# A change to a kernel

A Trainium2 kernel in raw Bass. Each change is traced through the code before it is run; then its result is given, and at the end why.

## The inputs

From the reference program:

~~~python
D_MODEL = 1024
BATCH = 1
SEQ = 512
DEPTH = 1
HEAD_DIM = 64
N_BRANCHES = 4
BRANCH_WIDTH = D_MODEL // 4
A_HEADS = BRANCH_WIDTH // HEAD_DIM
A_PATTERNS = ((128, 1), (512, 4), (2048, 16))
A_BLOCK = 128
B_HEADS = BRANCH_WIDTH // HEAD_DIM
B_LATENT = D_MODEL // 16
IDX_HEADS = 8
IDX_DIM = 32
TOPK_MAX = 256
TOPK_DIV = 4
Q_BLOCK = 128
C_HEADS = 4
C_KEY_DIM = 32
C_VAL_DIM = BRANCH_WIDTH // C_HEADS
C_GATE_RANK = 16
C_GATE_TAU = 16.0
C_CHUNK = 64
D_HEADS = 4
D_HEAD_SIZE = BRANCH_WIDTH // D_HEADS
D_DECAY_RANK = 16
D_ICLR_RANK = 16
D_GATE_RANK = 32
D_GN_EPS = 64e-5
D_IN_WIDTH = 3 * BRANCH_WIDTH + D_DECAY_RANK + D_ICLR_RANK + D_GATE_RANK
RPB_BUCKETS = 32
RPB_MAX_DIST = 2048
RPB_HEADS = A_HEADS + B_HEADS
MOE_GROUPS = 4
MOE_PER_GROUP = 8
MOE_EXPERTS = MOE_GROUPS * MOE_PER_GROUP
MOE_TOPK = 2
MOE_HIDDEN = 256
DN_ALPHA = (2 * DEPTH) ** 0.25
DN_BETA = (8 * DEPTH) ** -0.25
LN_EPS = 1e-5
IN_WIDTH = sum(w for _, w in IN_SPLITS)
DEPTH_2 = 2
GRID_W = 64
def setup_inputs(seed=0):
    out = dict(first_inputs(seed))
    for name, value in second_inputs(seed + 1).items():
        if name != "x":
            out[name + "_2"] = value
    return out
def setup_inputs(seed=0):
    import zlib
    import numpy as np
    out = dict(_drawn_inputs(seed))
    spreads = {}
    factors = {'b_kv_gain': 3.473,
     'c_norm_gain': 3.212,
     'd_w2': 3.517,
     'd_a0': 3.596,
     'd_k_k': 8.0,
     'd_k_a': 3.297,
     'd_gn_w': 4.162,
     'd_gn_b': 8.0,
     'router_g_bias': 6.278,
     'router_e_bias': 6.493,
     'norm_mem_g_2': 8.0,
     'ret_norm_g_2': 6.73,
     'pool_scale_2': 4.256,
     'na_q_norm_g_2': 8.0,
     'na_k_norm_g_2': 8.0,
     'na_rpb_2': 56.615,
     'mem_q_norm_g_2': 8.0,
     'mem_k_norm_g_2': 8.0,
     'norm_ffn_g_2': 2.965}
    for name, (base, spread) in spreads.items():
        noise = np.random.default_rng([zlib.crc32(name.encode()), seed]).standard_normal(out[name].shape)
        drawn = base * np.exp(spread * noise) if base else spread * noise
        out[name] = __import__('jax').numpy.asarray(drawn.astype(out[name].dtype))
    for name, factor in factors.items():
        out[name] = (out[name] * factor).astype(out[name].dtype)
    return out
~~~

## The kernel

This version passes the check below. Parts that the changes do not touch are left out, as marked.

~~~python
import math
from contextlib import ExitStack, contextmanager
import numpy as np
import concourse.bass as bass
from concourse import mybir
F32 = mybir.dt.float32
F32R = mybir.dt.float32r
ALU = mybir.AluOpType
ACT = mybir.ActivationFunctionType
AX = mybir.AxisListType
SEQ, D, FF, LAYERS, EXPERTS = 512, 1024, 2816, 2, 32
KT = D // 128
CHUNK = 2048
SLOTS = 2
ALPHA = 2.0 ** 0.25
# ... lines 16 to 27 left out
CONSTS = 0
# ... lines 29 to 37 left out
T1_TILES = 21
T2 = dict(rq=0, rk=2, rg=4, pv=6, nq=8, nk=10, mq=12)
T2_TILES = 14
class Kernel:
    def __init__(self, nc, dram):
        self.nc, self.dram, self.tensors = nc, dram, 0
# ... lines 44 to 50 left out
class Stream:
    def __init__(self, nc, ctx, dram):
        self.dram = dram
# ... lines 54 to 56 left out
        self.zero = ctx.enter_context(nc.sbuf_tensor("w_zero", [128, 1], F32))
        self.loaded = [ctx.enter_context(nc.semaphore(f"w_loaded{s}")) for s in range(SLOTS)]
        self.rounded = ctx.enter_context(nc.semaphore("w_rounded"))
# ... lines 60 to 71 left out
    def load(self, sp, upto=None):
# ... lines 73 to 78 left out
    def divide(self, pool):
        for c in range(self.n_split, self.to_split):
# ... lines 81 to 84 left out
            pool.tensor_tensor(self.hi[:, s, :], self.raw[:, s, :], self.zero[:, 0:1].to_broadcast([128, CHUNK]),
                               ALU.add).then_inc(self.rounded, 1)
            pool.wait_ge(self.rounded, self.turn + (c + 1))
            pool.tensor_tensor(self.lo[:, s, :], self.raw[:, s, :], self.hi[:, s, :].bitcast(F32),
                               ALU.subtract).then_inc(self.split, 1)
# ... lines 90 to 105 left out
        self.released(pe.matmul(out, hi, moving[0], start=start, stop=False))
        pe.matmul(out, hi, moving[1], start=False, stop=False)
        return pe.matmul(out, lo, moving[0], start=False, stop=stop)
# ... lines 109 to 116 left out
def stage(k, *names):
    nc = k.nc
    with ExitStack() as ctx:
        sems = [ctx.enter_context(nc.semaphore(n)) for n in names]
        with nc.Block(no_gpsimd_drain=True) as block:
            yield (block, *sems)
        for s in sems:
            nc.sync.sem_clear(s)
        nc.all_engine_barrier()
@contextmanager
def memory(k, **shapes):
    with ExitStack() as ctx:
        out = []
        for name, shape in shapes.items():
            dt = F32
            if shape[0] == "r":
                dt, shape = F32R, shape[1:]
            k.tensors += 1
            out.append(ctx.enter_context(k.nc.sbuf_tensor(f"{name}_{k.tensors}", [128, *shape], dt)))
# ... lines 136 to 174 stand in the diff
            for j in range(tiles):
# ... lines 176 to 181 stand in the diff
            for m, (_, width) in enumerate(token_major):
                if m:
                    pe.wait_ge(rows_copied, m)
                for t in range(KT):
                    still = [(moving[0][:, t, 128 * q:128 * q + 128], moving[1][:, t, 128 * q:128 * q + 128])
                             for q in range(nt)]
# ... lines 188 to 195 stand in the diff
            for m, (rows, width) in enumerate(token_major):
                dve.wait_ge(rows_ready, m + 1)
# ... lines 198 to 203 stand in the diff
                nrm_y=(3, n)) as (sq, mu, rstd, cent, y), \
            stage(k, "summed", "mean_ready", "centred", "squared", "square_used", "log_ready", "rstd_ready",
                  "scaled", "rounded", "tile_done", "vector_order", "loads_in") as (
                block, summed, mean_ready, centred, squared, square_used, log_ready, rstd_ready, scaled, rounded,
                tile_done, order, loads_in):
        x = cent if mean else src
        @block.sync
        def _(sp):
            for dst, from_dram in loads:
                sp.dma_start(dst, from_dram).then_inc(loads_in, 16)
# ... lines 214 to 224 left out
        def _(act):
# ... lines 226 to 232 left out
            act.activation(rstd[:, :], k.bank[1][:, 0:n], ACT.Ln, scale=1.0 / D, bias=eps).then_inc(log_ready, 1)
            act.wait_ge(log_ready, 1)
            act.activation(rstd[:, :], rstd[:, :], ACT.Exp, scale=-0.5).then_inc(rstd_ready, 1)
            if hi is not None:
                if loads:
                    act.wait_ge(loads_in, 16 * len(loads))
                for t in range(KT):
                    act.wait_ge(scaled, t + 1)
                    act.activation(hi[:, t, :], y[:, t % 3, :], ACT.Identity, scale=gain(t),
                                   bias=0.0 if bias is None else bias(t)).then_inc(rounded, 1)
        @block.vector
        def _(dve):
            if mean:
# ... lines 246 to 248 left out
                for t in range(KT):
                    dve.tensor_tensor(cent[:, t, :], src[:, t, :], mu[:, :], ALU.subtract).then_inc(centred, 1)
            dve.wait_ge(rstd_ready, 1)
            if loads:
                dve.wait_ge(loads_in, 16 * len(loads))
            for i in range(KT + 1):
# ... lines 255 to 262 left out
                if out is not None:
                    last = dve.tensor_scalar(out[:, t, :], y[:, t % 3, :], gain(t), bias(t), ALU.mult, ALU.add)
                    if hi is not None:
                        last.then_inc(order, 1)
                        dve.wait_ge(order, t + 1)
                        dve.wait_ge(rounded, t + 1)
                        last = dve.tensor_tensor(lo[:, t, :], out[:, t, :], hi[:, t, :].bitcast(F32), ALU.subtract)
                else:
                    dve.wait_ge(rounded, t + 1)
# ... lines 272 to 288 stand in the diff
            @block.tensor
            def _(pe):
                for dt in range(KT):
                    for n in range(4):
                        u = 4 * dt + n
                        if u >= 2:
                            pe.wait_ge(banks_free, u - 1)
# ... lines 296 to 298 left out
                        last.then_inc(gate_ready, 1)
                        if u == 0:
                            pe.wait_ge(branch_split, KT)
                        for c in range(2):
                            last = ws.product(pe, b[:, :], (yh[:, 2 * n + c, :], yl[:, 2 * n + c, :]), c == 0, c == 1)
                        last.then_inc(branch_ready, 1)
            @block.scalar
            def _(act):
                for u in range(4 * KT):
                    act.wait_ge(gate_ready, u + 1)
                    if u >= 2:
                        act.wait_ge(banks_free, u - 1)
                    act.activation(sig[:, u % 2, :], k.bank[2 * (u % 2)][:, :], ACT.Sigmoid).then_inc(
                        sigmoid_ready, 1)
            @block.vector
            def _(dve):
                step = Order(dve, order)
                for t in range(KT):
                    step(dve.tensor_copy(yh[:, t, :], k.yb[:, t, :]))
                    dve.tensor_tensor(yl[:, t, :], k.yb[:, t, :], yh[:, t, :].bitcast(F32), ALU.subtract).then_inc(
                        branch_split, 1)
                for dt in range(KT):
                    for n in range(4):
                        u = 4 * dt + n
                        dve.wait_ge(sigmoid_ready, u + 1)
                        dve.wait_ge(branch_ready, u + 1)
                        dve.tensor_tensor(part[:, 0 if n == 0 else 1, :], sig[:, u % 2, :],
                                          k.bank[2 * (u % 2) + 1][:, :], ALU.mult).then_inc(banks_free, 1)
                        dve.wait_ge(banks_free, u + 1)
# ... lines 328 to 333 left out
    ws = k.ws
# ... lines 335 to 337 left out
        def _(sp):
            ws.load(sp)
        @block.gpsimd
        def _(pool):
            ws.divide(pool)
        @block.tensor
        def _(pe):
            for dt in range(KT):
                if dt >= 2:
                    pe.wait_ge(product_added, dt - 1)
                for t in range(tiles_in):
                    last = ws.product(pe, k.bank[dt % 2][:, :], (hi[:, t, :], lo[:, t, :]), t == 0,
                                      t == tiles_in - 1)
                last.then_inc(product_ready, 1)
        @block.vector
        def _(dve):
            for dt in range(KT):
                dve.wait_ge(product_ready, dt + 1)
                dve.scalar_tensor_tensor(k.res[:, dt, :], k.res[:, dt, :], scale_residual, k.bank[dt % 2][:, :],
                                         ALU.mult, ALU.add).then_inc(product_added, 1)
def attention(k, units, outs, strip_loads=(), strips_per=1):
# ... lines 359 to 365 left out
    with memory(k, att_p=(3, SEQ), att_t=(2, SEQ), att_s=(3, 4)) as (prob, probt, small), \
# ... lines 367 to 375 left out
        def _(sp):
            for s, (dst, src) in enumerate(strip_loads):
                if s >= 2:
                    sp.wait_ge(biased, last_of_strip[s - 2] + 1)
                sp.dma_start(dst, src).then_inc(strip_sem[s % 2], 16)
# ... lines 381 to 410 left out
        def _(act):
            for i in range(n_units + 2):
                if i < n_units:
                    u = units[i]
                    act.wait_ge(biased, i + 1)
                    act.activation(prob[:, i % 3, 0:u["n"]], prob[:, i % 3, 0:u["n"]], ACT.Exp,
                                   bias=small[:, i % 3, 0:1], accum_out=small[:, i % 3, 1:2]).then_inc(exp_ready, 1)
# ... lines 418 to 425 left out
        def _(dve):
            step = Order(dve, order)
            waited = -1
            for i in range(n_units + 1):
                if i < n_units:
# ... lines 431 to 435 left out
                    if u["strip"] is not None and u["strip"] != waited:
# ... lines 437 to 454 left out
                    if last_of_pair[pair] == v and pair >= 1:
                        dve.wait_ge(unit_done, last_of_pair[pair - 1] + 1)
                        dve.tensor_copy(outs[pair - 1], pair_bank(pair - 1)[:, :]).then_inc(pair_copied, 1)
# ... lines 458 to 487 stand in the diff
            stage(k, "squared", "summed", "log_ready", "rstd_ready", "finished", "vector_order") as (
                block, squared, summed, log_ready, rstd_ready, finished, order):
        @block.tensor
        def _(pe):
            for i, job in enumerate(jobs):
                pe.wait_ge(squared, i + 1)
                if i >= 2:
                    pe.wait_ge(log_ready, i - 1)
                pe.matmul(k.bank[i % 2][:, 0:n], blk, sq[:, i % 2, :], start=True, stop=True).then_inc(summed, 1)
        @block.scalar
        def _(act):
            for i in range(len(jobs) + 1):
                if i < len(jobs):
                    if i >= 2:
                        act.wait_ge(summed, i - 1)
                    act.activation(sq[:, i % 2, :], jobs[i]["src"], ACT.Square).then_inc(squared, 1)
                if i >= 1:
# ... lines 505 to 508 left out
                    act.activation(r[:, b, :], k.bank[b][:, 0:n], ACT.Ln, scale=jobs[i - 1]["scale"],
                                   bias=jobs[i - 1]["eps"]).then_inc(log_ready, 1)
# ... lines 511 to 513 left out
        def _(dve):
            step = Order(dve, order)
            for i, job in enumerate(jobs):
                dve.wait_ge(rstd_ready, i + 1)
                job["finish"](dve, step, r[:, i % 2, :]).then_inc(finished, 1)
                dve.wait_ge(finished, i + 1)
# ... lines 520 to 527 left out
        def _(pe):
            for i, (_, srcs) in enumerate(jobs):
                if i >= 2:
                    pe.wait_ge(turned_copied, i - 1)
                for j, s in enumerate(srcs):
                    last = pe.transpose(k.bank[i % 2][:, 128 * j:128 * j + 128], s, const(k, "ident"))
                last.then_inc(turned, 1)
        @block.vector
        def _(dve):
            for i, (out, srcs) in enumerate(jobs):
                dve.wait_ge(turned, i + 1)
                dve.tensor_copy(out, k.bank[i % 2][:, 0:128 * len(srcs)]).then_inc(turned_copied, 1)
def select_keys(k, pj, lowt, select):
    heads, keep = 8, 128
    with memory(k, ix_rel=(2, SEQ), ix_score=(SEQ,), ix_top=(8,)) as (rel, score, top), \
# ... lines 543 to 546 left out
        def _(pe):
            for u, (i, h) in enumerate(units):
                if u >= 2:
                    pe.wait_ge(rel_ready, u - 1)
                rows = slice(32 * (h % 4), 32 * (h % 4) + 32)
                pe.matmul(k.bank[u % 2][:, 0:128 * i + 128],
                          pj[rows, T1["iq"] + h // 4, 128 * i:128 * i + 128],
                          pj[rows, T1["ik"], 0:128 * i + 128], start=True, stop=True).then_inc(score_ready, 1)
        @block.scalar
        def _(act):
            for u, (i, h) in enumerate(units):
                act.wait_ge(score_ready, u + 1)
                if u >= 2:
                    act.wait_ge(rel_used, u - 1)
                n = 128 * i + 128
                act.activation(rel[:, u % 2, 0:n], k.bank[u % 2][:, 0:n], ACT.Relu, scale=32 ** -0.5).then_inc(
                    rel_ready, 1)
# ... lines 564 to 585 left out
def mixers_ab(k, pj, av, bias_dram):
    yb = k.yb
    kv = pj[:, T1["ckv"], :]
    g = k.par1[:, P1["kv_gain"]:P1["kv_gain"] + 1]
    head_norm(k, [dict(src=kv, scale=1.0 / 64, eps=k.eps[:, 1:2], finish=gained(kv, g))])
    with memory(k, low_t=(4, 128), kv_t=(4, 128), strips=(2, STRIP)) as (lowt, kvt, strips):
        tiles = [slice(128 * t, 128 * t + 128) for t in range(4)]
        turn(k, [(lowt[:, :, :], [pj[:, T1["low"], t] for t in tiles]),
# ... lines 594 to 600 stand in the diff
            rows = slice(64 * (h % 2), 64 * (h % 2) + 64)
            loads.append((strips[:, head % 2, :],
                          bass.AP(tensor=bias_dram.tensor, offset=128 * 1024 * head + 127,
                                  ap=[[1023, 128], [1, STRIP]])))
            for i in range(4):
# ... lines 606 to 613 left out
                units.append(dict(q=q, keys=keys, n=n, scale=0.125, strip=head, values=values, pair=2 * b + h // 2,
                                  bias=strips[:, head % 2, 384 - 128 * i:384 - 128 * i + n],
# ... lines 616 to 619 left out
def small_products(k, jobs):
    with stage(k, "product_ready", "product_copied") as (block, product_ready, product_copied):
        @block.tensor
        def _(pe):
            for i, (_, lhs, rhs, _) in enumerate(jobs):
                if i >= 2:
                    pe.wait_ge(product_copied, i - 1)
                pe.matmul(k.bank[i % 2][:, 0:rhs.shape[-1]], lhs, rhs, start=True, stop=True).then_inc(
                    product_ready, 1)
        @block.vector
        def _(dve):
            for i, (out, _, rhs, scale) in enumerate(jobs):
                dve.wait_ge(product_ready, i + 1)
                b = k.bank[i % 2][:, 0:rhs.shape[-1]]
                if scale is None:
                    dve.tensor_copy(out, b).then_inc(product_copied, 1)
                else:
                    dve.tensor_scalar(out, b, scale, None, ALU.mult).then_inc(product_copied, 1)
def mixer_c(k, pj, cv):
# ... lines 639 to 641 left out
    with memory(k, cum=(SEQ,), dec=(8,), e_tmp=(SEQ,), qd=(SEQ,), ki=(SEQ,), ku=(SEQ,), kut=(4, 128), att=(4, 4, 128),
                st=(8, 256)) as (cum, dec, tmp, qd, ki, ku, kut, att, st):
        with stage(k, "gate_ready", "abs_ready", "exp_ready", "log_ready", "cum_ready", "decays_ready",
# ... lines 645 to 647 left out
            def _(pe):
                pe.matmul(k.bank[0][:, :], k.mats1[96:112, 0:128], pj[96:112, T1["low"], :], start=True,
                          stop=True).then_inc(gate_ready, 1)
# ... lines 651 to 737 left out
        def _(act):
            for p in range(2):
                g = pj[:, T1["cg"] + p, :]
                act.activation(g, g, ACT.Silu).then_inc(silu_ready, 1)
# ... lines 742 to 749 left out
def mixer_d(k, pj, av, cv):
# ... lines 751 to 764 left out
    with memory(k, tl=(SEQ,), zs=(2, 4)) as (tl, zs):
        with stage(k, "vector_order") as (block, order):
            @block.vector
            def _(dve):
                step = Order(dve, order)
                for j, t in enumerate([R, R + 1, K_, K_ + 1, V, V + 1, T1["low"]]):
                    z = pj[:, t, :]
                    step(dve.tensor_tensor(sh[:, 1:SEQ], z[:, 0:SEQ - 1], z[:, 1:SEQ], ALU.subtract))
                    step(dve.tensor_scalar(sh[:, 0:1], z[:, 0:1], -1.0, None, ALU.mult))
                    step(dve.scalar_tensor_tensor(z, sh, p1("mu", j), z, ALU.mult, ALU.add))
# ... lines 775 to 787 left out
            def _(pe):
                pe.wait_ge(inner_ready, 3)
                for m, rows in enumerate((slice(0, 16), slice(32, 48), slice(64, 96))):
                    for p in range(2):
                        pe.matmul(k.bank[2 * m + p][:, :], k.mats1[rows, 128 * p:128 * p + 128], tl[rows, :],
                                  start=True, stop=True).then_inc(low_ready, 1)
# ... lines 794 to 812 left out
            def _(pe):
                for p in range(2):
                    pe.matmul(k.bank[2 + p][:, :], const(k, "blk64"), bonus[p], start=True, stop=True)
                for p in range(2):
                    pe.wait_ge(squared, p + 1)
                    pe.matmul(k.bank[p][:, :], const(k, "blk64"), (tl[:, :], sh)[p], start=True, stop=True).then_inc(
                        summed, 1)
# ... lines 820 to 864 left out
        tiles = [slice(128 * t, 128 * t + 128) for t in range(4)]
        jobs = []
        for dst, src in ((vt, [pj[:, V + p, :] for p in range(2)]), (btt, bt), (ktt, [kt[:, 0, :], kt[:, 1, :]])):
# ... lines 868 to 877 left out
            def _(pe):
                for p in range(2):
                    pe.matmul(k.bank[p][:, :], const(k, "blk64"), y[p], start=True, stop=True).then_inc(
                        mean_ready, 1)
            @block.vector
            def _(dve):
                step = Order(dve, order)
                for p in range(2):
                    dve.wait_ge(mean_ready, p + 1)
                    step(dve.scalar_tensor_tensor(y[p], k.bank[p][:, :], -1.0 / 64, y[p], ALU.mult, ALU.add))
# ... lines 888 to 899 left out
    rows = [slice(64 * (h % 2), 64 * (h % 2) + 64) for h in range(4)]
# ... lines 901 to 907 left out
    before = lambda c, n: SETS * (c // 2) + n
    with memory(k, d_own=(9, SEQ), d_r=(2, 256), d_u=(2, 256), d_z=(2, 64)) as (own, rr_all, uu_all, z), \
            stage(k, "even_products", "odd_products", "even_evacuated", "odd_evacuated", "vector_order") as (
                block, even_products, odd_products, even_evacuated, odd_evacuated, order):
        tiles = free + [own[:, 0, :]]
# ... lines 913 to 1082 left out
def route(k, gate_dram):
    ws = k.ws
    ws.plan(8)
    bias = k.mats1[:, 512:548]
    four = lambda name: const(k, name).rearrange("p (q e) -> p q e", q=4)
    with memory(k, lg=(4, 128), pick=(4, 4), m=(4, 8), le=(4, 32), hot=(4, 32), hot2=(4, 32), gate=(4, 32),
                wide=(4, 32), gate_t=(512,)) as (lg, pick, m, le, hot, hot2, gate, wide, gate_t), \
# ... lines 1090 to 1094 left out
        def _(sp):
            ws.load(sp)
            sp.wait_ge(turned_copied, 1)
            sp.dma_start(gate_dram, gate_t[0:32, :]).then_inc(stored, 16)
            sp.wait_ge(stored, 16)
        @block.gpsimd
        def _(pool):
            ws.divide(pool)
# ... lines 1103 to 1113 left out
        def _(act):
            act.wait_ge(best_ready, 1)
            act.activation(m[:, :, 4:8], lg[:, :, 0:4], ACT.Exp).then_inc(exp_ready, 1)
            act.wait_ge(best_ready, 2)
            act.activation(m[:, :, 3:4], m[:, :, 3:4], ACT.Exp).then_inc(exp_ready, 1)
# ... lines 1119 to 1161 left out
def experts(k, gate_dram):
    ws = k.ws
# ... lines 1164 to 1166 left out
    with memory(k, hh=("r", 8, SEQ), hl=("r", 8, SEQ), gates=(4, SEQ), silu=(2, SEQ), mid=(2, SEQ)) as (
# ... lines 1168 to 1173 left out
        def _(sp):
            with sp.Fori(0, turns) as i:
                row = gate_dram[i, :].partition_broadcast(128).rearrange("p (e t) -> p e t", e=4)
# ... lines 1177 to 1183 left out
        def _(pool):
            with pool.Fori(0, turns) as i:
                ws.turn = i * per
                ws.n_split, ws.to_split = c0 + 1, c0 + 1 + per
                ws.divide(pool)
# ... lines 1189 to 1210 left out
        def _(act):
            with act.Fori(0, turns) as i:
                for u in range(8):
                    act.wait_ge(gate_ready, i * 8 + (u + 1))
                    act.activation(silu[:, u % 2, :], k.bank[2 * (u % 2)][:, :], ACT.Silu).then_inc(silu_ready, 1)
# ... lines 1216 to 1248 left out
    ws.turn = 0
    ws.blocks = 16 * (c0 + total)
    ws.n_loaded, ws.n_split = c0 + total + 3, c0 + total + 1
def retention(k, pj, rv):
    par = lambda n, j=0: k.par2[:, P2[n] + j:P2[n] + j + 1]
    rotate = const(k, "rotate")
    with memory(k, decays=(4, STRIP)) as decays:
        with memory(k, tabs=(2 * SEQ + 2 * STRIP,), rot_t=(SEQ,), lgam=(3, 8)) as (tabs, tmp, lgam):
# ... lines 1257 to 1262 left out
                def _(sp):
                    sp.dma_start(tabs[:, :], k.dram["tables"][:, 0:2 * SEQ + 2 * STRIP]).then_inc(tables_in, 16)
                @block.tensor
                def _(pe):
                    for j in range(4):
                        if j >= 2:
                            pe.wait_ge(rotated_read, j - 1)
                        pe.matmul(k.bank[j % 2][:, :], rotate, pj[:, T2["rq"] + j, :], start=True, stop=True).then_inc(
                            rotated, 1)
# ... lines 1272 to 1302 left out
        with memory(k, wsc=(2, 4, SEQ)) as wsc:
# ... lines 1304 to 1340 left out
        def _(act):
            for p in range(2):
                g = pj[:, T2["rg"] + p, :]
                act.activation(g, g, ACT.Silu).then_inc(silu_done, 1)
    def finish(p):
        y = k.yb[:, p, :]
        def run(dve, step, rstd):
            step(dve.tensor_tensor(y, y, rstd, ALU.mult))
# ... lines 1349 to 1363 stand in the diff
                step(dve.memset(padded[:, :, :], 0.0))
                step(dve.memset(sums[:, :, :], 1.0))
                for p in range(2):
# ... lines 1367 to 1370 left out
                for g in range(4):
                    h = POOL_WINDOWS[g] // 2
                    r, p = slice(64 * (g % 2), 64 * (g % 2) + 64), g // 2
                    step(dve.tensor_tensor(sums[r, p, 0:SEQ], padded[r, p, 8 + h:8 + h + SEQ],
                                           padded[r, p, 8 - h:8 - h + SEQ], ALU.subtract))
                dve.wait_ge(counts_in, 16)
                for p in range(2):
                    step(dve.tensor_tensor(sums[:, p, 0:SEQ], sums[:, p, 0:SEQ], share[:, p, :], ALU.mult))
                    step(dve.tensor_tensor(sums[:, p, 0:SEQ], sums[:, p, 0:SEQ], pj[:, T2["pv"] + p, :],
# ... lines 1380 to 1414 stand in the diff
    normalise(k, k.res, lambda t: par("mix", t), None, eps, False, k.xh, k.xl,
              loads=[(k.par2[:, :], k.dram["params2"][i, :, :]), (k.mats2[:, :], k.dram["mats2"][i, :, :])])
# ... lines 1417 to 1423 stand in the diff
                    def _(sp):
                        sp.dma_start(memt[:, :, :], k.dram["memT"]).then_inc(mem_in, 16)
                        sp.wait_ge(mem_in, 16)
                normalise(k, memt, lambda t: par("mem", t), None, eps, False, memh, meml, n=256)
                project(k, 2, mk, [(mv, 256)], (memh, meml), 256)
            jobs = []
            for name, gain in (("nq", "naq"), ("nk", "nak"), ("mq", "memq")):
                for p in range(2):
                    src = pj[:, T2[name] + p, :]
                    jobs.append(dict(src=src, scale=1.0 / 64, eps=eps, finish=gained(src, par(gain))))
            head_norm(k, jobs)
# ... lines 1435 to 1443 stand in the diff
                    for q in range(4):
                        cols = slice(128 * q, 128 * q + 128)
                        b = bias[:, h, 7 - 2 * q:15 - 2 * q, :].rearrange("p r c -> p (r c)")
                        units.append(dict(q=pj[rows, T2["nq"] + h // 2, cols], keys=pj[rows, T2["nk"] + h // 2, :],
                                          n=SEQ, scale=0.125, bias=b, select=None, strip=None, rows=rows, cols=cols,
# ... lines 1449 to 1460 left out
def feed_forward(k):
    ws = k.ws
    nf = FF // 128
    with memory(k, fh=("r", nf, SEQ), fl=("r", nf, SEQ), silu=(2, SEQ), mid=(1, SEQ)) as (fh, fl, silu, mid):
        ws.plan(nf * 16)
        with stage(k, "act_ready", "lin_ready", "silu_ready", "pair_read", "vector_order") as (
                block, act_ready, lin_ready, silu_ready, pair_read, order):
            @block.sync
            def _(sp):
                ws.load(sp)
            @block.gpsimd
            def _(pool):
                ws.divide(pool)
# ... lines 1474 to 1484 left out
            def _(act):
                for j in range(nf):
                    act.wait_ge(act_ready, j + 1)
                    act.activation(silu[:, j % 2, :], k.bank[2 * (j % 2)][:, :], ACT.Silu).then_inc(silu_ready, 1)
            @block.vector
            def _(dve):
                step = Order(dve, order)
                for j in range(nf):
                    dve.wait_ge(silu_ready, j + 1)
                    dve.wait_ge(lin_ready, j + 1)
                    dve.tensor_tensor(mid[:, 0, :], silu[:, j % 2, :], k.bank[2 * (j % 2) + 1][:, :],
                                      ALU.mult).then_inc(pair_read, 1)
                    dve.wait_ge(pair_read, j + 1)
# ... lines 1498 to 1509 stand in the diff
        def _(dve):
            for t in range(KT):
                dve.tensor_scalar(k.res[:, t, :], k.res[:, t, :], ALPHA, None, ALU.mult).then_inc(scaled, 1)
def store_out(k, c0):
    ws = k.ws
    end = c0 + LAYERS * LAYER_CHUNKS
    with stage(k, "stored") as (block, stored):
        @block.sync
        def _(sp):
            sp.dma_start(k.dram["outT"], k.res[:, :, :]).then_inc(stored, 16)
            sp.wait_ge(stored, 16)
            for c in (end + 1, end + 2):
                sp.wait_ge(ws.loaded[c % SLOTS], 16 * (c // SLOTS + 1))
def debug(k, name, ap):
    if name not in k.dram:
        return
    with stage(k, "dbg") as (block, dbg):
        @block.sync
        def _(sp):
            sp.dma_start(k.dram[name], ap).then_inc(dbg, 16)
            sp.wait_ge(dbg, 16)
def build(nc, dram, stop=""):
    with ExitStack() as ctx:
        k = Kernel(nc, dram)
        k.bank = [ctx.enter_context(nc.psum_tensor(f"bank{b}", [128, 512], F32)) for b in range(8)]
        k.ws = Stream(nc, ctx, dram["weights"])
        k.xh, k.xl, k.res, k.consts, k.par1, k.par2, k.mats1, k.mats2, k.eps = ctx.enter_context(memory(
            k, xh=("r", KT, SEQ), xl=("r", KT, SEQ), res=(KT, SEQ), consts=(CONSTS,), par1=(P1_COLS,),
            par2=(P2_COLS,), mats1=(548,), mats2=(256,), eps=(4,)))
# ... lines 1539 to 1548 stand in the diff
                mixer_d(k, pj, av, cv)
# ... lines 1550 to 1557 stand in the diff
        debug(k, "dbg_x1", k.res[:, :, :])
        route(k, gate_dram.rearrange("g (e t) -> (g e) t", e=4))
        scale_residual(k)
        experts(k, gate_dram)
        normalise(k, k.res, lambda t: par("ln_g", 8 + t), lambda t: par("ln_b", 8 + t), k.eps[:, 0:1], True,
# ... lines 1563 to 1586 left out
def weight_stream(v):
# ... lines 1588 to 1611 left out
    for l in range(LAYERS):
        w2 = v["w_in_2"][l]
        sec = [w2[:, 256 * n:256 * n + 256] for n in range(9)]
        rq, rk, rv, rg, pv, nq, nk, nv, mq = sec
# ... lines 1616 to 1666 left out
def layer_tables():
    half = 32
# ... lines 1669 to 1693 left out
def device_arrays(v):
# ... lines 1695 to 1703 left out
    tab = np.zeros((34, 8), f32)
# ... lines 1705 to 1723 left out
    bias = np.concatenate([v["router_g_bias"][0], v["router_e_bias"][0]])
    a["mats1"] = np.concatenate([low, uv, np.tile(bias[None, :], (128, 1))], axis=1)
# ... lines 1726 to 1745 left out
def kernel(**inputs):
# ... lines 1747 to 1750 left out
    dram = {k: nc.dram_tensor(k, x.shape, F32, kind="ExternalInput").ap() for k, x in arrays.items()}
    dram["outT"] = nc.dram_tensor("outT", (128, 8, SEQ), F32, kind="ExternalOutput").ap()
# ... lines 1753 to 1756 left out
~~~

## The check

Each version is built for the chip and then run in the instruction-level simulator with its race detector on. The run must end, and the outputs must be finite and agree with the reference within bounds. A version can fail by a data race, a semaphore race, a deadlock, NaN or inf, wrong values, a read of memory that it has not written, or a refusal by the build. The simulator fills memory that was never written with NaN and refuses most reads of bytes that still belong to an earlier tile.

## Change 1, to the kernel above

~~~diff
--- before.py
+++ after.py
@@ -136,39 +136,56 @@
         yield out[0] if len(out) == 1 else out
 def const(k, name, rows=slice(0, 128)):
     return k.consts[rows, CONST[name]:CONST[name] + _widths[name]]
-def load_start(k):
-    with stage(k, "zeroed", "loaded_in", "rounded_x") as (block, zeroed, loaded_in, rounded_x):
-        @block.sync
-        def _(sp):
-            sp.dma_start(k.consts[:, :], k.dram["consts"]).then_inc(loaded_in, 16)
-            sp.dma_start(k.res[:, :, :], k.dram["xT"]).then_inc(loaded_in, 16)
-            sp.dma_start(k.par1[:, :], k.dram["params1"]).then_inc(loaded_in, 16)
-            sp.dma_start(k.mats1[:, :], k.dram["mats1"]).then_inc(loaded_in, 16)
-        @block.vector
-        def _(dve):
-            dve.memset(k.ws.zero[:, :], 0.0).then_inc(zeroed, 1)
-            dve.memset(k.eps[:, 0:1], 1e-5).then_inc(zeroed, 1)
-            dve.memset(k.eps[:, 1:2], 1e-6).then_inc(zeroed, 1)
-            dve.memset(k.eps[:, 2:3], 64e-5).then_inc(zeroed, 1)
-            dve.memset(k.eps[:, 3:4], 1.0).then_inc(zeroed, 1)
-            dve.wait_ge(loaded_in, 64)
-            for t in range(KT):
-                dve.tensor_copy(k.xh[:, t, :], k.res[:, t, :]).then_inc(rounded_x, 1)
-                dve.wait_ge(rounded_x, t + 1)
-                last = dve.tensor_tensor(k.xl[:, t, :], k.res[:, t, :], k.xh[:, t, :].bitcast(F32), ALU.subtract)
-            last.then_inc(zeroed, 1)
-def project(k, tiles, out, token_major, moving=None, n_moving=SEQ):
+def split_start(k):
+    names = ("zeroed", "consts_in", "x_in", "rounded_x", "split_x")
+    def scalar(act, zeroed, consts_in, x_in, rounded_x, split_x):
+        for t in range(KT):
+            act.dma_start(k.res[:, t, :], k.dram["xT"][:, t, :]).then_inc(x_in, 16)
+        act.dma_start(k.consts[:, :], k.dram["consts"]).then_inc(consts_in, 16)
+        act.dma_start(k.par1[:, :], k.dram["params1"]).then_inc(consts_in, 16)
+        act.dma_start(k.mats1[:, :], k.dram["mats1"]).then_inc(consts_in, 16)
+        act.wait_ge(consts_in, 48)
+    def gpsimd(pool, zeroed, *_):
+        pool.wait_ge(zeroed, 1)
+    def tensor(pe, t, zeroed, consts_in, x_in, rounded_x, split_x):
+        pe.wait_ge(split_x, t + 1)
+    def vector(dve, zeroed, consts_in, x_in, rounded_x, split_x):
+        dve.memset(k.ws.zero[:, :], 0.0).then_inc(zeroed, 1)
+        dve.memset(k.eps[:, 0:1], 1e-5).then_inc(zeroed, 1)
+        dve.memset(k.eps[:, 1:2], 1e-6).then_inc(zeroed, 1)
+        dve.memset(k.eps[:, 2:3], 64e-5).then_inc(zeroed, 1)
+        dve.memset(k.eps[:, 3:4], 1.0).then_inc(zeroed, 1)
+        for t in range(KT):
+            if t == 0:
+                dve.wait_ge(x_in, 16 * KT)
+            dve.tensor_copy(k.xh[:, t, :], k.res[:, t, :]).then_inc(rounded_x, 1)
+            dve.wait_ge(rounded_x, t + 1)
+            dve.tensor_tensor(k.xl[:, t, :], k.res[:, t, :], k.xh[:, t, :].bitcast(F32), ALU.subtract).then_inc(
+                split_x, 1)
+    return names, dict(scalar=scalar, gpsimd=gpsimd, tensor=tensor, vector=vector)
+def project(k, tiles, out, token_major, moving=None, n_moving=SEQ, first=None, aside=None):
     ws = k.ws
     moving = moving or (k.xh, k.xl)
     nt = n_moving // 128
     ws.plan(tiles * KT + sum(KT * w // 128 for _, w in token_major))
-    with stage(k, "product_ready", "product_copied", "rows_ready", "rows_copied") as (
-            block, product_ready, product_copied, rows_ready, rows_copied):
+    first_names, first_run = first or ((), {})
+    aside_names, aside_run = aside or ((), {})
+    with stage(k, "product_ready", "product_copied", "rows_ready", "rows_copied", *first_names, *aside_names) as (
+            block, product_ready, product_copied, rows_ready, rows_copied, *sems):
+        first_sems, aside_sems = sems[:len(first_names)], sems[len(first_names):]
         @block.sync
         def _(sp):
             ws.load(sp)
+            if "sync" in aside_run:
+                aside_run["sync"](sp, *aside_sems)
+        @block.scalar
+        def _(act):
+            if "scalar" in first_run:
+                first_run["scalar"](act, *first_sems)
         @block.gpsimd
         def _(pool):
+            if "gpsimd" in first_run:
+                first_run["gpsimd"](pool, *first_sems)
             ws.divide(pool)
         @block.tensor
         def _(pe):
@@ -176,6 +193,8 @@
                 if j >= 2:
                     pe.wait_ge(product_copied, j - 1)
                 for t in range(KT):
+                    if j == 0 and "tensor" in first_run:
+                        first_run["tensor"](pe, t, *first_sems)
                     last = ws.product(pe, k.bank[j % 2][:, 0:n_moving],
                                       (moving[0][:, t, 0:n_moving], moving[1][:, t, 0:n_moving]), t == 0, t == KT - 1)
                 last.then_inc(product_ready, 1)
@@ -188,8 +207,12 @@
                     last = ws.product_tm(pe, [k.bank[4 + q][:, 0:width] for q in range(nt)], still, width // 128,
                                          t == 0, t == KT - 1)
                 last.then_inc(rows_ready, 1)
+                if m == 0 and "tensor" in aside_run:
+                    aside_run["tensor"](pe, *aside_sems)
         @block.vector
         def _(dve):
+            if "vector" in first_run:
+                first_run["vector"](dve, *first_sems)
             for j in range(tiles):
                 dve.wait_ge(product_ready, j + 1)
                 dve.tensor_copy(out[:, j, 0:n_moving], k.bank[j % 2][:, 0:n_moving]).then_inc(product_copied, 1)
@@ -198,6 +221,8 @@
                 for q in range(nt):
                     last = dve.tensor_copy(rows[:, q, :], k.bank[4 + q][:, 0:width])
                 last.then_inc(rows_copied, 1)
+                if m == 0 and "vector" in aside_run:
+                    aside_run["vector"](dve, *aside_sems)
 def normalise(k, src, gain, bias, eps, mean, hi=None, lo=None, out=None, n=SEQ, loads=()):
     ones = const(k, "ones")
     with memory(k, nrm_sq=(2, n), nrm_mean=(n,), nrm_rstd=(n,), nrm_c=(KT, n) if mean else (1, 1),
@@ -272,17 +297,21 @@
                     last = dve.scalar_tensor_tensor(lo[:, t, :], y[:, t % 3, :], gain(t), hi[:, t, :].bitcast(F32),
                                                     ALU.mult, ALU.subtract)
                 last.then_inc(tile_done, 1)
-def merge(k, scale_residual):
+def merge(k, scale_residual, x_dram=None):
     ws = k.ws
     with memory(k, yh=("r", KT, SEQ), yl=("r", KT, SEQ), mh=("r", KT, SEQ), ml=("r", KT, SEQ), sig=(2, SEQ),
                 part=(2, SEQ)) as (yh, yl, mh, ml, sig, part):
         ws.plan(KT * 40)
         with stage(k, "gate_ready", "sigmoid_ready", "branch_ready", "banks_free", "branch_rounded", "merge_order",
-                   "branch_split") as (block, gate_ready, sigmoid_ready, branch_ready, banks_free, rounded, order,
-                                       branch_split):
+                   "branch_split", "x_in") as (block, gate_ready, sigmoid_ready, branch_ready, banks_free, rounded,
+                                               order, branch_split, x_in):
             @block.sync
             def _(sp):
+                if x_dram is not None:
+                    sp.dma_start(k.res[:, :, :], x_dram).then_inc(x_in, 16)
                 ws.load(sp)
+                if x_dram is not None:
+                    sp.wait_ge(x_in, 16)
             @block.gpsimd
             def _(pool):
                 ws.divide(pool)
@@ -458,30 +487,26 @@
             pair = units[-1]["pair"]
             dve.wait_ge(unit_done, n_units)
             dve.tensor_copy(outs[pair], pair_bank(pair)[:, :]).then_inc(pair_copied, 1)
-def distance_bias(k, bias_dram):
-    with memory(k, rows=(1024,), tab=(8,), bias_rows=(1024,)) as (rows, tab, out), \
-            stage(k, "rows_in", "bias_ready", "bias_copied", "bias_stored") as (
-                block, rows_in, bias_ready, bias_copied, bias_stored):
-        @block.sync
-        def _(sp):
-            sp.dma_start(rows[0:34, :], k.dram["dist_rows"]).then_inc(rows_in, 16)
-            sp.dma_start(tab[0:34, :], k.dram["rpb"]).then_inc(rows_in, 16)
-            sp.wait_ge(bias_copied, 2)
-            for h in range(8):
-                row = out[h:h + 1, :].rearrange("p (a x) -> p a x", a=1).to_broadcast([1, 128, 1024])
-                sp.dma_start(bias_dram[h:h + 1, :, :], row).then_inc(bias_stored, 16)
-            sp.wait_ge(bias_stored, 128)
-        @block.tensor
-        def _(pe):
-            pe.wait_ge(rows_in, 32)
-            for j in range(2):
-                pe.matmul(k.bank[j][0:8, :], tab[0:34, :], rows[0:34, 512 * j:512 * j + 512], start=True,
-                          stop=True).then_inc(bias_ready, 1)
-        @block.vector
-        def _(dve):
-            for j in range(2):
-                dve.wait_ge(bias_ready, j + 1)
-                dve.tensor_copy(out[0:8, 512 * j:512 * j + 512], k.bank[j][0:8, :]).then_inc(bias_copied, 1)
+def distance_bias(k, bias_dram, rows, tab, out):
+    names = ("rows_in", "bias_ready", "bias_copied", "bias_stored")
+    def sync(sp, rows_in, bias_ready, bias_copied, bias_stored):
+        sp.dma_start(rows[0:34, :], k.dram["dist_rows"]).then_inc(rows_in, 16)
+        sp.dma_start(tab[0:34, :], k.dram["rpb"]).then_inc(rows_in, 16)
+        sp.wait_ge(bias_copied, 2)
+        for h in range(8):
+            row = out[h:h + 1, :].rearrange("p (a x) -> p a x", a=1).to_broadcast([1, 128, 1024])
+            sp.dma_start(bias_dram[h:h + 1, :, :], row).then_inc(bias_stored, 16)
+        sp.wait_ge(bias_stored, 128)
+    def tensor(pe, rows_in, bias_ready, bias_copied, bias_stored):
+        pe.wait_ge(rows_in, 32)
+        for j in range(2):
+            pe.matmul(k.bank[2 + j][0:8, :], tab[0:34, :], rows[0:34, 512 * j:512 * j + 512], start=True,
+                      stop=True).then_inc(bias_ready, 1)
+    def vector(dve, rows_in, bias_ready, bias_copied, bias_stored):
+        for j in range(2):
+            dve.wait_ge(bias_ready, j + 1)
+            dve.tensor_copy(out[0:8, 512 * j:512 * j + 512], k.bank[2 + j][0:8, :]).then_inc(bias_copied, 1)
+    return names, dict(sync=sync, tensor=tensor, vector=vector)
 def head_norm(k, jobs, n=SEQ):
     blk = const(k, "blk64")
     with memory(k, hn_sq=(2, n), hn_r=(2, n)) as (sq, r), \
@@ -594,7 +619,6 @@
                  (kvt[:, :, :], [pj[:, T1["ckv"], t] for t in tiles])])
         select = k.res[:, 0:3, :]
         select_keys(k, pj, lowt, select)
-        distance_bias(k, bias_dram)
         units, loads = [], []
         for head in range(8):
             b, h = divmod(head, 4)
@@ -1349,15 +1373,18 @@
             return dve.scalar_tensor_tensor(y, y, par("ret", p), pj[:, T2["rg"] + p, :], ALU.mult, ALU.mult)
         return run
     head_norm(k, [dict(src=k.yb[:, p, :], scale=1.0 / 64, eps=k.eps[:, 1:2], finish=finish(p)) for p in range(2)])
-def pooling(k, pj):
+def pooling(k, pj, loads):
     n = SEQ + 16
     with memory(k, padded=(2, n), sums=(2, n), share=(2, SEQ)) as (padded, sums, share):
-        with stage(k, "counts_in", "vector_order") as (block, counts_in, order):
+        with stage(k, "counts_in", "loads_in", "vector_order") as (block, counts_in, loads_in, order):
             @block.sync
             def _(sp):
                 at = 2 * SEQ + 2 * STRIP
                 sp.dma_start(share[:, :, :], k.dram["tables"][:, at:at + 2 * SEQ].rearrange(
                     "p (a t) -> p a t", a=2)).then_inc(counts_in, 16)
+                for dst, src in loads:
+                    sp.dma_start(dst, src).then_inc(loads_in, 16)
+                sp.wait_ge(loads_in, 16 * len(loads))
             @block.vector
             def _(dve):
                 step = Order(dve, order)
@@ -1380,35 +1407,33 @@
                                            ALU.subtract))
         small_products(k, [(k.yb[:, 2 + p, :], k.mats2[:, 128 * p:128 * p + 128], sums[:, p, 0:SEQ],
                             k.par2[:, P2["pool"] + p:P2["pool"] + p + 1]) for p in range(2)])
-def grid_bias(k, layer, bias, bias_dram):
-    with memory(k, tab=(60,), made=(4096,)) as (tab, made), \
-            stage(k, "rows_in", "bias_ready", "bias_copied", "bias_stored", "bias_in") as (
-                block, rows_in, bias_ready, bias_copied, bias_stored, bias_in):
-        @block.sync
-        def _(sp):
-            sp.dma_start(made[64:96, :], k.dram["na_rows"]).then_inc(rows_in, 16)
-            sp.dma_start(tab[64:96, :], k.dram["na_rpb"][layer, :, :]).then_inc(rows_in, 16)
-            sp.wait_ge(bias_copied, 8)
-            sp.dma_start(bias_dram, made[0:60, :]).then_inc(bias_stored, 16)
-            sp.wait_ge(bias_stored, 16)
-            for half in range(2):
-                for h in range(4):
-                    src = bass.AP(tensor=bias_dram.tensor, offset=15 * 4096 * h, ap=[[64, 64], [4096, 15], [1, 64]])
-                    sp.dma_start(bias[64 * half:64 * half + 64, h, half:half + 15, :], src).then_inc(bias_in, 16)
-            sp.wait_ge(bias_in, 128)
-        @block.tensor
-        def _(pe):
-            pe.wait_ge(rows_in, 32)
-            for j in range(8):
-                if j >= 2:
-                    pe.wait_ge(bias_copied, j - 1)
-                pe.matmul(k.bank[j % 2][0:60, :], tab[64:96, :], made[64:96, 512 * j:512 * j + 512], start=True,
-                          stop=True).then_inc(bias_ready, 1)
-        @block.vector
-        def _(dve):
-            for j in range(8):
-                dve.wait_ge(bias_ready, j + 1)
-                dve.tensor_copy(made[0:60, 512 * j:512 * j + 512], k.bank[j % 2][0:60, :]).then_inc(bias_copied, 1)
+def grid_bias(k, layer, bias_dram, tab, made):
+    names = ("rows_in", "bias_ready", "bias_copied", "bias_stored")
+    def sync(sp, rows_in, bias_ready, bias_copied, bias_stored):
+        sp.dma_start(made[64:96, :], k.dram["na_rows"]).then_inc(rows_in, 16)
+        sp.dma_start(tab[64:96, :], k.dram["na_rpb"][layer, :, :]).then_inc(rows_in, 16)
+        sp.wait_ge(bias_copied, 8)
+        sp.dma_start(bias_dram, made[0:60, :]).then_inc(bias_stored, 16)
+        sp.wait_ge(bias_stored, 16)
+    def tensor(pe, rows_in, bias_ready, bias_copied, bias_stored):
+        pe.wait_ge(rows_in, 32)
+        for j in range(8):
+            if j >= 2:
+                pe.wait_ge(bias_copied, j - 1)
+            pe.matmul(k.bank[2 + j % 2][0:60, :], tab[64:96, :], made[64:96, 512 * j:512 * j + 512], start=True,
+                      stop=True).then_inc(bias_ready, 1)
+    def vector(dve, rows_in, bias_ready, bias_copied, bias_stored):
+        for j in range(8):
+            dve.wait_ge(bias_ready, j + 1)
+            dve.tensor_copy(made[0:60, 512 * j:512 * j + 512], k.bank[2 + j % 2][0:60, :]).then_inc(bias_copied, 1)
+    return names, dict(sync=sync, tensor=tensor, vector=vector)
+def grid_bias_loads(bias, bias_dram):
+    out = []
+    for half in range(2):
+        for h in range(4):
+            src = bass.AP(tensor=bias_dram.tensor, offset=15 * 4096 * h, ap=[[64, 64], [4096, 15], [1, 64]])
+            out.append((bias[64 * half:64 * half + 64, h, half:half + 15, :], src))
+    return out
 def layer(k, i, bias_dram):
     par = lambda n, j=0: k.par2[:, P2[n] + j:P2[n] + j + 1]
     eps = k.eps[:, 1:2]
@@ -1417,7 +1442,8 @@
     with memory(k, yb=(KT, SEQ)) as k.yb:
         with memory(k, pj2=(T2_TILES, SEQ), rv=(4, 256), nv=(4, 256), mk=(2, 256), mv=(2, 256)) as (
                 pj, rv, nv, mk, mv):
-            project(k, T2_TILES, pj, [(rv, 256), (nv, 256)])
+            with memory(k, tab=(60,), made=(4096,)) as (tab, made):
+                project(k, T2_TILES, pj, [(rv, 256), (nv, 256)], aside=grid_bias(k, i, bias_dram, tab, made))
             with memory(k, memt=(KT, 256), memh=("r", KT, 256), meml=("r", KT, 256)) as (memt, memh, meml):
                 with stage(k, "mem_in") as (block, mem_in):
                     @block.sync
@@ -1435,9 +1461,8 @@
             head_norm(k, [dict(src=mk[:, p, :], scale=1.0 / 64, eps=eps, finish=gained(mk[:, p, :], par("memk")))
                           for p in range(2)], n=256)
             retention(k, pj, rv)
-            pooling(k, pj)
             with memory(k, na_bias=(4, 16, 64)) as bias:
-                grid_bias(k, i, bias, bias_dram)
+                pooling(k, pj, grid_bias_loads(bias, bias_dram))
                 units = []
                 for h in range(4):
                     rows = slice(64 * (h % 2), 64 * (h % 2) + 64)
@@ -1498,12 +1523,6 @@
                     step(dve.tensor_copy(fh[:, j, :], mid[:, 0, :]))
                     step(dve.tensor_tensor(fl[:, j, :], mid[:, 0, :], fh[:, j, :].bitcast(F32), ALU.subtract))
         add_product(k, nf, fh, fl, 1.0)
-def reload_x(k):
-    with stage(k, "x_in") as (block, x_in):
-        @block.sync
-        def _(sp):
-            sp.dma_start(k.res[:, :, :], k.dram["xT"]).then_inc(x_in, 16)
-            sp.wait_ge(x_in, 16)
 def scale_residual(k):
     with stage(k, "scaled") as (block, scaled):
         @block.vector
@@ -1539,10 +1558,11 @@
         bias_dram = nc.dram_tensor("distance_bias", (8, 128, 1024), F32, kind="Internal").ap()
         gate_dram = nc.dram_tensor("expert_gates", (8, 4 * SEQ), F32, kind="Internal").ap()
         grid_dram = nc.dram_tensor("grid_bias", (60, 4096), F32, kind="Internal").ap()
-        load_start(k)
         with memory(k, yb=(KT, SEQ)) as k.yb:
             with memory(k, pj=(T1_TILES, SEQ), av=(4, 256), cv=(4, 256)) as (pj, av, cv):
-                project(k, T1_TILES, pj, [(av, 256), (cv, 256)])
+                with memory(k, rows=(1024,), tab=(8,), bias_rows=(1024,)) as (rows, tab, bias_rows):
+                    project(k, T1_TILES, pj, [(av, 256), (cv, 256)], first=split_start(k),
+                            aside=distance_bias(k, bias_dram, rows, tab, bias_rows))
                 debug(k, "dbg_pj", pj[:, :, :])
                 mixers_ab(k, pj, av, bias_dram)
                 mixer_c(k, pj, cv)
@@ -1550,8 +1570,7 @@
                 debug(k, "dbg_yb", k.yb[:, :, :])
             if stop == "mixers":
                 return
-            reload_x(k)
-            merge(k, ALPHA)
+            merge(k, ALPHA, k.dram["xT"])
         par = lambda n, j: k.par1[:, P1[n] + j:P1[n] + j + 1]
         normalise(k, k.res, lambda t: par("ln_g", t), lambda t: par("ln_b", t), k.eps[:, 0:1], True, k.xh, k.xl,
                   out=k.res)
~~~

### Trace

1. The hunks in order.
 - `load_start` becomes `split_start`: xT loaded in 8 DMAs from the ACT queue, with semaphores `x_in`, `consts_in`, `split_x`, `zeroed`.
 - `project` gains `first` and `aside` hooks on SP, ACT, Pool, PE and DVE.
 - `merge` loads xT into `k.res` under `x_in`.
 - `distance_bias` becomes hooks using banks 2 and 3; its call leaves `mixers_ab`.
 - `pooling` takes `loads`, with semaphore `loads_in`.
 - `grid_bias` becomes hooks using banks 2 and 3; its eight readback DMAs become `grid_bias_loads`.
 - `layer` opens `tab`, `made` around `project`, and `na_bias` around `pooling`.
 - `reload_x` goes; `build` wires the hooks.

2. `split_start`, data. Does PE read `xh[:, t]` before it is split? DVE waits `x_in` for 128 (8 DMAs × 16, the full sum). For t=0 the copy makes `rounded_x` 1, DVE waits 1, and the subtract makes `split_x` 1. PE waits `t + 1` before the product of t, so t=0 needs 1, t=4 needs 5, t=7 needs 8. Later j re-read the same tiles. The Trainium skill's DMA page says only the full semaphore count means that the data landed, and the full sum is what is waited for. Closed by `pe.wait_ge(split_x, t + 1)`.

3. `ws.zero`. Pool reads it in `divide`. The first memset raises `zeroed` to 1, and `pool.wait_ge(zeroed, 1)` stands before `ws.divide(pool)`. The four eps memsets add later increments on the same in-order engine. Consts, par1 and mats1 sum to 48, waited on ACT before the block ends; nothing inside `project` reads them. ACT may issue DMAs (HWDGE). Closed.

4. Banks of the asides. Product tiles use banks 0 and 1, token-major rows use 4 to 7, the asides use 2 and 3. In `grid_bias`, j=2 reuses bank 2 after `bias_copied` reaches 1, and j=7 reuses bank 3 after 6. DVE writes `made[0:60]` while PE reads `made[64:96]`: disjoint partitions. No collision.

5. Does the PE aside wait on DVE in a circle? DVE copies rows for m=0, raises `rows_copied` to 1, then runs its aside. PE's aside comes before its wait `rows_copied, 1` for m=1. DVE's increment precedes its own aside waits, so no circle arises between these two.

6. Does the PE aside wait on SP in a circle? SP runs `ws.load(sp)` and only then issues the two DMAs that raise `rows_in` to 32. PE stops at `pe.wait_ge(rows_in, 32)` after m=0, before m=1. So `ws.load` must finish without any matmul of m=1. Its body and `plan` are left out; printed lines fix its end point. `experts` leaves `ws.blocks = 16 * (c0 + total)`, `n_loaded = c0 + total + 3`, `n_split = c0 + total + 1`. `store_out` waits on loads of `end + 1` and `end + 2`. So a stage ending at a chunk boundary E splits through chunk E and loads through E+2.

7. Slots. `divide` reads `raw[:, s]` and writes `hi[:, s]` and `lo[:, s]`, while loads are counted in `loaded[c % SLOTS]` with SLOTS = 2. Loading E+2 overwrites raw chunk E, so it needs chunk E split. Splitting E overwrites hi and lo of chunk E−2, so it needs PE to have released E−2.

8. The layer's `project`. Blocks: 14 × 8 = 112, plus 8 × 2 = 16 for `rv` and 16 for `nv`, 144 in all, or 9 chunks of 2048/128 = 16 blocks. It starts on a boundary e in layer 0, since `experts` sets the block count to a multiple of 16, and E = e+9. SP must load e+11, Pool must split e+9, and PE must have released e+7. Chunk e+7 is blocks 112 to 127: exactly m=0. Chunk e+8, blocks 128 to 143, is m=1.

9. When is e+7 released? In `product` the release wraps the first matmul of a block: `self.released(pe.matmul(out, hi, moving[0], ...))`. Two more matmuls of that block follow, reading the same hi and then lo. A release there cannot mean that this block's own chunk is finished, or Pool could overwrite weights those matmuls still read. It is sound as a signal for the previous chunk: the Trainium skill's TensorE page says matmuls start and complete in program order, so the first matmul of a new chunk completes after all of the old. On that reading e+7 is released by block 128, the first block of m=1.

10. Following it. After block 127 PE enters the aside and waits for 32 on `rows_in`. Block 128 is behind that wait. Pool waits for the release of e+7 before splitting e+9; SP inside `ws.load` waits for that split before loading e+11; the `rows_in` DMAs come after. PE waits on SP, SP on Pool, Pool on PE. Before the change `grid_bias` was a stage of its own, with no weight loading ahead of its DMAs.

11. The first `project`. 168 + 32 = 200 blocks; the aside follows block 183. If the split end is 200 // 16 + 1 = 13, the last split is chunk 12, needing chunk 10, which is released at block 176: it passes. Rounded up (14), chunk 13 needs chunk 11, released at block 192 behind the aside, and it would stop here. The formula is left out. `product_tm`, which drives m=0, is left out too; had it released at block 127 itself, step 10 would not close the circle.

12. The rest. `merge` writes `k.res` under `x_in`, SP waits 16 before the stage ends, and the stage barrier precedes `add_product`, which reads it. `pooling` reads `grid_dram` after `bias_stored` 16 in an earlier stage, and waits 16 × 8 = 128 on `loads_in` before attention reads the bias. `distance_bias` stores are waited to 128 before `mixers_ab`. These close.

13. Weighing. Data, banks and residual close. The one fault is the circle of step 10; given a release on the next chunk's first matmul, it is certain on every schedule, because the numbers align exactly with chunk e+7. The left-out release lines leave some doubt. The forecast is a hang in the layer's projection, if not already in the first one.

Verdict before the run: it deadlocks (chance of passing: 22 in 100).

### Result

The version deadlocked.

~~~text
DeadlockException: Deadlock detected!
simulate(): machine quiescent with 48 timeline(s) still parked — deadlock:
  core 0 I-1001: parked on SemWait { wait: SyncWait { sync_type: semaphore, id: 115, ant_name: Some("bias_ready"), wait_mode: sem_ge_imm, wait_value: Some(1), wait_reg: None }, receive_overhead_ns: 7 }
  core 0 I-1019: parked on SemWait { wait: SyncWait { sync_type: semaphore, id: 97, ant_name: Some("barrier_Pool_Activation_PE_DVE_SP_release"), wait_mode: sem_ge_imm, wait_value: Some(1), wait_reg: None }, receive_overhead_ns: 4 }
  core 0 I-176: parked on SemWait { wait: SyncWait { sync_type: semaphore, id: 104, ant_name: Some("w_used"), wait_mode: sem_ge_imm, wait_value: Some(12), wait_reg: None }, receive_overhead_ns: 35 }
  core 0 I-81: parked on SemWait { wait: SyncWait { sync_type: semaphore, id: 103, ant_name: Some("w_split"), wait_mode: sem_ge_imm, wait_value: Some(14), wait_reg: None }, receive_overhead_ns: 0 }
[cut]
~~~

## Trying a fix

Step 11's rounded-up case, the circle of step 10 in the first `project`: `w_used` 12 is likely Pool awaiting chunk 11 (block 192), `w_split` 14 SP awaiting chunk 13, and `bias_ready` 1 the DVE aside. PE must issue every weight product before its aside. The message is cut.

~~~diff
--- before.py
+++ after.py
@@ -208,5 +208,5 @@
                                          t == 0, t == KT - 1)
                 last.then_inc(rows_ready, 1)
-                if m == 0 and "tensor" in aside_run:
+                if m == len(token_major) - 1 and "tensor" in aside_run:
                     aside_run["tensor"](pe, *aside_sems)
         @block.vector
@@ -222,5 +222,5 @@
                     last = dve.tensor_copy(rows[:, q, :], k.bank[4 + q][:, 0:width])
                 last.then_inc(rows_copied, 1)
-                if m == 0 and "vector" in aside_run:
+                if m == len(token_major) - 1 and "vector" in aside_run:
                     aside_run["vector"](dve, *aside_sems)
 def normalise(k, src, gain, bias, eps, mean, hi=None, lo=None, out=None, n=SEQ, loads=()):
~~~

All 200 blocks, and all 144 in each layer, now precede `rows_in`, so `ws.load` and `ws.divide` get the releases they had before the change. SP then feeds the aside, and DVE copies the last rows first. Both callers are mended, with banks 2 and 3 and all counts unchanged. The remaining risk is a later fault that the hang hid, in `merge` or in `pooling`. Chance of passing: 87 in 100.

The patched version passed the check.

The pass bears out the circle in the first projection; the patched version was not run on a chip. It cures the fault, but gives up the bias products' place between the two token-major groups. "PE must issue every weight product before its aside" is false: issuing the two `rows_in` DMAs before `ws.load(sp)` also opens PE's wait. "(block 192)" guesses at left-out release lines. The printed part of the message does not show PE's wait for `rows_in`; that link is read from the code, and the waits inside `ws.load` and `ws.divide` that join the others are left out. Neither the DVE hunk nor the layer's hang was tested alone, so "Both callers are mended" is shown for the first projection only.

## Why change 1 failed

The rule is the code's: an engine's stream stays behind an unmet wait. SP therefore issues no aside DMA while `ws.load(sp)` is unfinished, and PE releases no further weights while it stands in its aside.

Before the change each bias stage came with no weight stream ahead of its DMAs, and the stage barrier let `project` finish its products and splits and issue its loads first. A chip would hang too: the Trainium skill's page on debugging hangs names unsatisfiable semaphore waits as a cause.

The trace in hindsight. Steps 6, 10 and 11 found the mechanism. Step 13 is false on the place: "The one fault is the circle of step 10". The circle met is that of step 11's second case, in the first projection; step 11 left the split end open, and the message settles it at 14, not 13. Step 9 inferred the release point from a left-out body. In the first projection that doubt does not matter: the aside follows block 183, inside chunk 11, and blocks 184 to 191 still need that chunk's weights. For the layer it does matter. Its hang was not run, and the patched version moves the aside behind the last group there as well, so the pass does not show whether step 10's reading was right.

To carry over. When a separate stage is folded into one whose DMA queue first runs a paced weight stream, check whether a DMA issued after that stream feeds a wait on the engine that must release the stream's slots, and count the chunk where that engine stops.
